# A change to a kernel

A Trainium2 kernel in Tile. Each change is traced through the code before it is run; then its result is given, and at the end why.

## The inputs

From the reference program:

~~~python
D_MODEL = 1024
BATCH = 1
SEQ = 1024
DEPTH = 2
GRID_W = 64
CTX_LEN = 256
N_BRANCH = 4
BRANCH_W = D_MODEL // 4
HEAD_DIM = 64
NA_HEADS = BRANCH_W // HEAD_DIM
WIN_H = 8
WIN_W = 16
MLA_HEADS = 4
MLA_NOPE = 64
MLA_ROPE = 32
MLA_V = BRANCH_W // MLA_HEADS
MLA_Q_LORA = 256
MLA_KV_LORA = 128
LRU_W = BRANCH_W
LRU_BLOCKS = 4
LRU_BW = LRU_W // LRU_BLOCKS
CONV_W = 4
LRU_C = 8.0
GQA_HEADS = BRANCH_W // HEAD_DIM
GQA_KV_HEADS = 2
ROPE_THETA = 10000.0
Q_BLOCK = 128
EPS = 1e-6
NA_SCALE = HEAD_DIM ** -0.5
MLA_SCALE = (MLA_NOPE + MLA_ROPE) ** -0.5
GQA_SCALE = HEAD_DIM ** -0.5
DEEPNORM_ALPHA = (2 * DEPTH) ** 0.25
DEEPNORM_BETA = (8 * DEPTH) ** -0.25
MIX_SPLITS = (BRANCH_W, BRANCH_W, BRANCH_W,
              MLA_Q_LORA, MLA_KV_LORA, MLA_ROPE,
              LRU_W,
              GQA_HEADS * HEAD_DIM, GQA_KV_HEADS * HEAD_DIM, GQA_KV_HEADS * HEAD_DIM)
MIX_COLS = sum(MIX_SPLITS)
SILU_COLS = N_BRANCH * BRANCH_W
MERGE_COLS = N_BRANCH * D_MODEL
~~~

The reference program's inputs, by name, type and shape:

~~~text
x: float32 [1, 1024, 1024]
c: float32 [1, 1024]
ctx: float32 [1, 256, 1024]
c_ctx: float32 [1024]
w_mod: float32 [2, 1024, 3072]
b_mod: float32 [2, 3072]
w_in: float32 [2, 1024, 7072]
na_rel_bias: float32 [2, 4, 15, 31]
mla_q_norm: float32 [2, 256]
mla_w_uq: float32 [2, 256, 384]
mla_kv_norm: float32 [2, 128]
mla_w_ukv: float32 [2, 128, 512]
lru_conv_w: float32 [2, 4, 256]
lru_conv_b: float32 [2, 256]
lru_w_a: float32 [2, 2, 4, 64, 64]
lru_b_a: float32 [2, 2, 256]
lru_w_x: float32 [2, 2, 4, 64, 64]
lru_b_x: float32 [2, 2, 256]
lru_lambda: float32 [2, 2, 256]
gqa_q_norm: float32 [2, 64]
gqa_k_norm: float32 [2, 64]
w_branch: float32 [2, 4, 256, 1024]
w_out: float32 [2, 1024, 1024]
ln_g: float32 [2, 1024]
ln_b: float32 [2, 1024]
~~~

## The kernel

This version passes the check below. Parts that the changes do not touch are left out, as marked.

~~~python
from contextlib import ExitStack
from functools import partial
import concourse.bass as bass
from concourse import mybir
from concourse._compat import with_exitstack
from concourse.masks import make_identity
F32 = mybir.dt.float32
F32R = mybir.dt.float32r
AF = mybir.ActivationFunctionType
ALU = mybir.AluOpType
AX = mybir.AxisListType
PSUM = bass.MemoryType.PSUM
DRAM = bass.MemoryType.DRAM
D = 1024
KC = D // 128
SEQ = 1024
CTX = 256
NT = SEQ + CTX
TT = NT // 128
CT = CTX // 128
EPS = 1e-6
ALPHA = 4.0 ** 0.25
NEG = -1.0e30
C_A, C_AV, C_M, C_L, C_G, C_Z, C_GATE = 0, 512, 768, 1184, 1440, 1952, 2976
E_LO, E_N = 1, 14
M_LO, M_N = 3, 9
V_ACT = 4
LAG = 2
M_PRE = 5
LN2_ACT = True
G_LAG = 1
X_ACT = (0, 2)
NORM = "da"
M_ORDER = (2, 3, 1, 0)
RATE_A = 3.0
W_A = 30
W_B = 26
NBIAS = (E_N + M_N) * 64
NA_KEYROW = [min(max(2 * j - 4, 0), 8) for j in range(8)]
NA_ROWS = [8, 8, 9, 9, 9, 9, 8, 8]
@with_exitstack
def hybrid_kernel(ctx: ExitStack, tc, a):
    nc = tc.nc
    pe, act, dve, pool, sp = nc.tensor, nc.scalar, nc.vector, nc.gpsimd, nc.sync
    const = ctx.enter_context(tc.tile_pool(name="const", bufs=1))
    big = ctx.enter_context(tc.tile_pool(name="big", bufs=1))
    wp = ctx.enter_context(tc.tile_pool(name="wp", bufs=10))
    sl = ctx.enter_context(tc.tile_pool(name="sl", bufs=12))
    tp = ctx.enter_context(tc.tile_pool(name="tp", bufs=2))
    sm = ctx.enter_context(tc.tile_pool(name="sm", bufs=6))
    lc = ctx.enter_context(tc.tile_pool(name="lc", bufs=2))
    dr = ctx.enter_context(tc.tile_pool(name="dr", bufs=2, space=DRAM))
    ps_mm = ctx.enter_context(tc.tile_pool(name="ps_mm", bufs=2, space=PSUM))
    ps_s = ctx.enter_context(tc.tile_pool(name="ps_s", bufs=3, space=PSUM))
    ps_t = ctx.enter_context(tc.tile_pool(name="ps_t", bufs=2, space=PSUM))
    ps_v = ctx.enter_context(tc.tile_pool(name="ps_v", bufs=1, space=PSUM))
    ids = [0]
    phase = ["start"]
    def nm(s):
        ids[0] += 1
        return f"{phase[0]}__{s}_{ids[0]}"
    def run(label, gen):
        weave((label, gen, 1))
    def weave(*streams):
        live = [[0, n, label, gen] for label, gen, n in streams]
        while live:
            s = min(live, key=lambda s: (s[0] + 0.5) / s[1])
            phase[0] = s[2]
            s[0] += 1
            if next(s[3], live) is live:
                live.remove(s)
    fill = {"gen": iter(()), "rate": 0.0, "due": 0.0}
    def tick(w=1.0):
        fill["due"] += w * fill["rate"]
        while fill["due"] >= 1.0:
            fill["due"] -= 1.0
            if next(fill["gen"], fill) is fill:
                fill["rate"] = fill["due"] = 0.0
    def chain(*parts):
        for label, gen in parts:
            while True:
                phase[0] = label
                if next(gen, parts) is parts:
                    break
                yield
    def mm():
        return ps_mm.tile([128, 512], F32, tag="mm", name=nm("mm"))
    def sbank():
        return ps_s.tile([128, 512], F32, tag="s", name=nm("s"))
    def tbank():
        return ps_t.tile([128, 512], F32, tag="t", name=nm("t"))
    turns = [0]
    def spare():
        turns[0] += 1
        tag = ("tmp", "ph", "tmp", "pl", "tmp", "ph", "pl")[turns[0] % 7]
        return tp.tile([128, 512], F32, tag=tag, name=nm("spare"), bufs=3 if tag == "tmp" else 2)
    def bank():
        turns[0] += 1
        return (mm, sbank, mm, sbank, sbank)[turns[0] % 5]()
    def slot(dt=F32, w=NT, s="sl"):
        return sl.tile([128, w], dt, tag="sl", name=nm(s))
    def tmp(w=512, dt=F32):
        return tp.tile([128, w], dt, tag="tmp", name=nm("tmp"), bufs=3)
    def small(w, s="sm"):
        return sm.tile([128, w], F32, tag=s, name=nm(s))
    ident = const.tile([128, 128], F32, name="ident")
    make_identity(nc, ident)
    mhalf = const.tile([128, 8], F32, name="mhalf")
    pool.memset(mhalf, -0.5)
    sc = const.tile([128, KC, 2], F32, name="sc")
    sp.dma_start(sc, a["cc"])
    sg = const.tile([128, KC, 2], F32, name="sg")
    act.activation(sg, sc, AF.Sigmoid)
    dve.tensor_mul(sc, sc, sg)
    def rope_tables(name, w, dst):
        t = dst.rearrange("p (a t w) -> p a t w", a=2, t=8)
        for i, c in enumerate("cs"):
            sp.dma_start(t[:, i], a[f"{name}_{c}"])
        return t[:, 0], t[:, 1]
    def bcast(dst, src_ap, n):
        sp.dma_start(dst, bass.AP(tensor=src_ap.tensor, offset=src_ap.offset, ap=[[0, 128], [1, n]]))
    def modulation(l, base, ncols, out, stage, sw):
        acc = ps_v.tile([128, 512], F32, tag="pv", name=nm("pm"))
        g = 4
        w_ = ncols // g
        n = ncols // 128
        bm = lc.tile([128, 16], F32, tag="bm", name=nm("bm"))
        sp.dma_start(bm[:, :n], a["b_mod"][l, :, base // 128:base // 128 + n])
        for k in range(KC):
            for h in range(ncols // sw):
                w = stage()
                c0 = base + h * sw
                sp.dma_start(w, a["w_mod"][l, k * 128:(k + 1) * 128, c0:c0 + sw])
                for j in range(sw // w_):
                    q = 32 * (h * sw // w_ + j)
                    pe.matmul(acc[q:q + 2, :w_], sc[:, k, :], w[:, j * w_:(j + 1) * w_],
                              start=k == 0, stop=k == KC - 1)
                yield
        tps = tbank()
        for j in range(g):
            row = tmp()
            act.copy(row[0:2, :w_], acc[32 * j:32 * j + 2, :w_])
            for i in range(w_ // 128):
                c = j * (w_ // 128) + i
                pe.transpose(tps[:, 2 * c:2 * c + 2], row[0:2, i * 128:(i + 1) * 128], ident[0:2, 0:2])
        mc = lc.tile([128, 2, 16], F32, tag="modc", name=nm("modc"), bufs=4)
        dve.tensor_tensor(mc[:, :, :n].rearrange("p s n -> p n s"),
                          tps[:, :2 * n].rearrange("p (n s) -> p n s", s=2),
                          bm[:, :n, None].to_broadcast([128, n, 2]), ALU.add)
        if n == 16:
            dve.tensor_scalar(mc[:, :, 8:16], mc[:, :, 8:16], 1.0, None, ALU.add)
        out["m"] = mc
        yield
    def rsqrt_cols(dst, src, mul):
        pool.tensor_scalar(dst, src, mul, EPS, ALU.mult, ALU.add)
        pool.tensor_tensor(dst, dst, mhalf[:, :dst.shape[-1]], ALU.pow)
    def row_stats(src):
        st = sm.tile([128, 2, 6], F32, tag="bnst", name=nm("bnst"))
        for i in range(2):
            dve.bn_stats(st[:, i, :], src[:, i * 512:(i + 1) * 512])
        mv = small(2, "mv")
        dve.bn_aggr(mv, st)
        rs = small(1, "rs")
        rsqrt_cols(rs, mv[:, 1:2], 1.0)
        return mv[:, 0:1], rs
    def layer_norm(x, on_act):
        mean, rs = row_stats(x)
        if on_act:
            nb = small(1, "nb")
            dve.scalar_tensor_tensor(nb, mean, -1.0, rs, ALU.mult, ALU.mult)
            act.activation(x, x, AF.Identity, bias=nb, scale=rs)
        else:
            dve.tensor_scalar(x, x, mean, rs, ALU.subtract, ALU.mult)
    def xm_tile(t, xn, mc, xh, xl):
        s = 1 if t < CT else 0
        ts = slice(t * 128, (t + 1) * 128)
        for h in range(2):
            pt = tbank()
            v = tmp()
            for i in range(4):
                k = 4 * h + i
                pe.transpose(pt[:, i * 128:(i + 1) * 128], xn[:, k * 128:(k + 1) * 128], ident)
            for i in range(4):
                k = 4 * h + i
                o, src = v[:, i * 128:(i + 1) * 128], pt[:, i * 128:(i + 1) * 128]
                if i < V_ACT:
                    act.activation(o, src, AF.Identity, bias=mc[:, s, k:k + 1], scale=mc[:, s, 8 + k:9 + k])
                else:
                    dve.tensor_scalar(o, src, mc[:, s, 8 + k:9 + k], mc[:, s, k:k + 1], ALU.mult, ALU.add)
            v3 = v.rearrange("p (k t) -> p k t", k=4)
            hi_lo(xh[:, 4 * h:4 * h + 4, ts], xl[:, 4 * h:4 * h + 4, ts], v3)
    def split_w(raw, shape):
        n = 1
        for d in shape[1:]:
            n *= d
        hi = wp.tile([128, 512], F32R, tag="whi", name=nm("whi"))
        lo = wp.tile([128, 512], F32R, tag="wlo", name=nm("wlo"))
        act.copy(hi[:, :n], raw[:, :n])
        dve.tensor_sub(lo[:, :n], raw[:, :n], hi[:, :n])
        if len(shape) == 3:
            return (hi[:, :n].rearrange("p (a b) -> p a b", a=shape[1]),
                    lo[:, :n].rearrange("p (a b) -> p a b", a=shape[1]))
        return hi[:, :n], lo[:, :n]
    def load_w(src, shape):
        n = 1
        for d in shape[1:]:
            n *= d
        raw = wp.tile([128, 512], F32, tag="wraw", name=nm("wraw"), bufs=2)
        dst = raw[:, :n]
        if len(shape) == 3:
            dst = dst.rearrange("p (a b) -> p a b", a=shape[1])
        sp.dma_start(dst, src)
        return split_w(raw, shape)
    def load_rows(w2, c0, n):
        return [load_w(w2[k * 128:(k + 1) * 128, c0:c0 + n], [128, n]) for k in range(KC)]
    def load_rows2(w2, c0):
        return [load_w(w2[k * 128:(k + 1) * 128, c0:c0 + 512], [128, 512]) for k in range(2)]
    def load_chunk(w2, c0, nk=KC):
        out = []
        for k0 in range(0, nk, 4):
            kk = min(4, nk - k0)
            hi, lo = load_w(w2[k0 * 128:(k0 + kk) * 128, c0:c0 + 128].rearrange("(k p) n -> p k n", p=128),
                            [128, kk, 128])
            out += [(hi[:, i, :], lo[:, i, :]) for i in range(kk)]
        return out
    def mm_a(ps, xs, ws, n0, n1, first=True, last=True):
        nk = len(ws)
        for k in range(nk):
            (xh, xl), (wh, wl) = xs(k), ws[k]
            pe.matmul(ps, xh, wh[:, n0:n1], start=first and k == 0, stop=False)
            pe.matmul(ps, xh, wl[:, n0:n1], start=False, stop=False)
            pe.matmul(ps, xl, wh[:, n0:n1], start=False, stop=last and k == nk - 1)
    def mm_b(ps, ws, xs, first=True, last=True):
        nk = len(ws)
        for k in range(nk):
            (wh, wl), (xh, xl) = ws[k], xs(k)
            pe.matmul(ps, wh, xh, start=first and k == 0, stop=False)
            pe.matmul(ps, wh, xl, start=False, stop=False)
            pe.matmul(ps, wl, xh, start=False, stop=last and k == nk - 1)
    def hi_lo(hi, lo, src):
        act.copy(hi, src)
        dve.tensor_sub(lo, src, hi)
    def layer(l, xh, xl, need_ctx, gate, finish, side, ahead=None):
        w_in = a["w_in"][l]
        q0t = 0 if need_ctx else CT
        groups = [(0, 256), (256, 512), (768, 512)]
        qgroups = groups if need_ctx else groups[1:]
        x0 = q0t * 128
        QS = slice(x0, NT)
        def xs_t(t):
            ts = slice(t * 128, (t + 1) * 128)
            return lambda k: (xh[:, k, ts], xl[:, k, ts])
        def xs_g(g):
            gs = slice(g[0], g[0] + g[1])
            return lambda k: (xh[:, k, gs], xl[:, k, gs])
        def dram(shape, dt, s):
            return dr.tile(shape, dt, tag=s, name=nm(s))
        qk_a = dram([2, 4, 128, NT], F32, "qka")
        qk_m = dram([2, 6, 128, NT], F32, "qkm")
        qk_g = dram([2, 3, 128, NT], F32, "qkg")
        v_a = dram([NT, 4, 128], F32, "va")
        v_m = dram([NT, 4, 128], F32, "vm")
        v_g = dram([NT, 2, 128], F32, "vg")
        gate_d = dram([KC, 128, NT], F32, "gates")
        u_d = [dram([2, 128, NT], F32, f"u{i}") for i in range(4)]
        def put_t(dst, t, first, src, rows=128):
            n = len(src)
            pt = tbank()
            for i, s in enumerate(src):
                r = s.shape[-1]
                pe.transpose(pt[:r, i * 128:(i + 1) * 128], s, ident)
            hi = tp.tile([128, 4, 128], F32R, tag="ph", name=nm("th"), bufs=2)
            lo = tp.tile([128, 4, 128], F32R, tag="pl", name=nm("tl"), bufs=2)
            p3 = pt.rearrange("p (a b) -> p a b", a=4)
            hi_lo(hi[:rows, :n, :], lo[:rows, :n, :], p3[:rows, :n, :])
            ts = slice(t * 128, (t + 1) * 128)
            for d, s in enumerate((hi, lo)):
                sp.dma_start(dst[d, first:first + n, :rows, ts].rearrange("c p t -> p c t"),
                             s.bitcast(F32)[:rows, :n, :])
        def put_v(dst, t, src3):
            n = src3.shape[1]
            vt = tp.tile([128, 4, 128], F32R, tag="ph", name=nm("vt"), bufs=2)
            hi_lo(vt[:, :n, :64], vt[:, :n, 64:], src3)
            sp.dma_start(dst[t * 128:(t + 1) * 128], vt.bitcast(F32)[:, :n, :])
        def rope(y, t2, h, e, cs, sn, t):
            w = 4 * e
            d4 = t2.rearrange("p (h f r e) -> p h f r e", h=h, f=2, r=2)
            y4 = y.rearrange("p h (f r e) -> p h f r e", f=2, r=2)
            s4 = sn[:, t - CT, :].rearrange("p (f r e) -> p f r e", f=2, r=2)
            for r in range(2):
                dve.tensor_mul(d4[:, :, :, r, :], y4[:, :, :, 1 - r, :],
                               s4[:, None, :, r, :].to_broadcast([128, h, 2, e]))
            dve.tensor_mul(y, y, cs[:, t - CT, None, :].to_broadcast([128, h, w]))
            dve.tensor_add(y, y, t2.rearrange("p (h w) -> p h w", h=h))
        def project(ws, first_col, n, take=mm):
            for t in range(TT - 2):
                ps = take()
                c0 = first_col(t)
                mm_a(ps[:, c0:n], xs_t(t), ws, c0, n)
                yield t, ps
            c0 = first_col(TT - 2)
            last = [(t, mm()) for t in range(TT - 2, TT)]
            for k in range(KC):
                for t, ps in last:
                    xs = xs_t(t)
                    mm_a(ps[:, c0:n], lambda j: xs(k), ws[k:k + 1], c0, n, k == 0, k == KC - 1)
            yield from last
        def g_steps():
            if ahead:
                next(ahead)
            tab = slot(w=1152, s="gtab")
            gains = tab[:, 1024:].rearrange("p (s e) -> p s e", s=2)
# ... lines 313 to 317 left out
            def first_col(t):
                if ahead:
                    for _ in range(4 if t < 2 else 2):
                        next(ahead, None)
                return 0 if t >= q0t else 256
            for t, ps in project(wg, first_col, 512, bank):
# ... lines 324 to 328 left out
                sq = tp.tile([128, 512], F32, tag="q", name=nm("sq"), bufs=2)
                act.activation(sq[:, c0:384], ps[:, c0:384], AF.Square)
                ss = small(6, "ss")
                dve.tensor_reduce(ss[:, h0:], sq[:, c0:384].rearrange("p (h e) -> p h e", e=64), AX.X, ALU.add)
                rsqrt_cols(ss[:, h0:], ss[:, h0:], 1.0 / 64)
                put_v(v_g, t, ps[:, 384:512].rearrange("p (h e) -> p h e", e=64))
                y = tmp()
                y3 = y[:, c0:384].rearrange("p (h e) -> p h e", e=64)
                dve.tensor_mul(y3, ps[:, c0:384].rearrange("p (h e) -> p h e", e=64),
# ... lines 338 to 344 left out
                if len(late) > G_LAG:
                    put_t(*late.pop(0))
                yield
            for p in late:
                put_t(*p)
        def put_u(i, c, y):
            w = load_chunk(w_in, C_Z + 256 * i + 128 * c)
            for g in qgroups:
                gs = slice(g[0], g[0] + g[1])
                ps = mm()
                mm_b(ps[:, :g[1]], w, xs_g(g))
                s = tmp()
                act.activation(s[:, :g[1]], ps[:, :g[1]], AF.Sigmoid)
                dve.tensor_mul(s[:, :g[1]], ps[:, :g[1]], s[:, :g[1]])
                dve.tensor_mul(y[:, gs], y[:, gs], s[:, :g[1]])
            sp.dma_start(u_d[i][c, :, QS], y[:, QS])
        def lru_steps():
            cols = lc.tile([128, 22], F32, tag="lrucols", name=nm("lrucols"), bufs=1)
            sp.dma_start(cols, a["lru_cols"][l])
            cw, cb, ba, bx, lam = cols[:, 0:8], cols[:, 8:10], cols[:, 10:14], cols[:, 14:18], cols[:, 18:22]
            f = [lc.tile([128, 4], F32, tag=f"sp{i}", name=nm("sp"), bufs=1) for i in range(5)]
            dve.tensor_scalar(f[0], lam, -1.0, None, ALU.mult)
            dve.tensor_tensor(f[1], f[0], lam, ALU.min)
            act.activation(f[1], f[1], AF.Exp)
            dve.tensor_scalar(f[2], f[1], 2.0, None, ALU.add)
            dve.reciprocal(f[2], f[2])
# ... lines 371 to 379 left out
            ca = lc.tile([128, 4], F32, tag="ca", name=nm("ca"), bufs=1)
            cn = lc.tile([128, 4], F32, tag="cn", name=nm("cn"), bufs=1)
            dve.tensor_scalar(ca, f[0], -8.0, None, ALU.mult)
            dve.tensor_scalar(cn, f[0], 8.0, None, ALU.mult)
            for c in range(2):
                wx = load_chunk(w_in, C_L + 128 * c)
                x = slot(s="lrux")
                for g in groups:
                    ps = sbank()
                    mm_b(ps[:, :g[1]], wx, xs_g(g))
                    act.copy(x[:, g[0]:g[0] + g[1]], ps[:, :g[1]])
                    yield
                xc = slot(s="lruc")
                dve.tensor_scalar(xc, x, cw[:, c * 4 + 2:c * 4 + 3], cb[:, c:c + 1], ALU.mult, ALU.add)
                for j, d in ((0, -2), (1, -1), (3, 1)):
                    for s0, s1 in ((0, CTX), (CTX, NT)):
                        o = slice(s0 - min(d, 0), s1 - max(d, 0))
                        i = slice(s0 + max(d, 0), s1 + min(d, 0))
                        dve.scalar_tensor_tensor(xc[:, o], x[:, i], cw[:, c * 4 + j:c * 4 + j + 1], xc[:, o],
                                                 ALU.mult, ALU.add)
                xch, xcl = slot(F32R, s="lruh"), slot(F32R, s="lrul")
                hi_lo(xch, xcl, xc)
                yield
                yield
                hs = []
                raw = wp.tile([128, 512], F32, tag="wraw", name=nm("wraw"), bufs=2)
# ... lines 406 to 411 left out
                gh = tp.tile([128, 4, 128], F32R, tag="q", name=nm("gh"), bufs=2)
                gl = tp.tile([128, 4, 128], F32R, tag="q", name=nm("gl"), bufs=2)
                hi_lo(gh, gl, raw.rearrange("p (n e) -> p n e", e=128))
                for d in range(2):
                    ri = []
                    for gi, bias in enumerate((ba, bx)):
                        wh, wl = gh[:, 2 * d + gi, :], gl[:, 2 * d + gi, :]
                        o = slot(s="lrug")
                        for g in groups:
                            gs = slice(g[0], g[0] + g[1])
                            ps = sbank()
                            mm_b(ps[:, :g[1]], [(wh, wl)], lambda k: (xch[:, gs], xcl[:, gs]))
                            act.activation(o[:, gs], ps[:, :g[1]], AF.Sigmoid, bias=bias[:, 2 * d + c:2 * d + c + 1])
                        ri.append(o)
                        yield
                    r, i = ri
                    dc = slice(2 * d + c, 2 * d + c + 1)
                    th = slot(s="lrut")
                    dve.tensor_mul(i, i, xc)
                    act.activation(th, r, AF.Tanh, scale=cn[:, dc])
                    act.activation(r, r, AF.Exp, scale=ca[:, dc])
                    h = slot(s="lruo")
                    dve.tensor_mul(h, r, r)
                    dve.scalar_tensor_tensor(th, h, 1.0, th, ALU.add, ALU.mult)
                    act.activation(th, th, AF.Sqrt)
                    dve.tensor_mul(i, i, th)
                    if d == 0:
# ... lines 439 to 446 left out
                    hs.append(h)
                    yield
                dve.tensor_add(hs[0][:, QS], hs[0][:, QS], hs[1][:, QS])
                put_u(2, c, hs[0])
                yield
        later = []
        def defer(f, keep):
            later.append(f)
            while len(later) > keep:
                later.pop(0)()
        def attend(h, y, units, loadq, scores, vt):
            o = 64 * (h % 2)
            for qts, blocks in units:
                qs = loadq(qts[0] * 128, 128 * len(qts))
                pts = []
                for qi, qt in enumerate(qts):
                    pts.append(scores(qs, qt, qi))
                    tick()
                defer(partial(values, o, y, qts, blocks, pts, vt), 1)
                yield
        def values(o, y, qts, blocks, pts, vt):
            nq = 128 * len(qts)
            pv = ps_v.tile([128, 256], F32, tag="pv", name=nm("pv"))
            nb = len(blocks)
            def turn(b0):
                bl = blocks[b0:b0 + 2]
                tb = tbank()
                for bi, (vb, col, n) in enumerate(bl):
                    for qi in range(len(qts)):
                        c = bi * 256 + qi * 128
                        pe.transpose(tb[:n, c:c + 128], pts[qi][:, col:col + n], ident)
                ph = tp.tile([128, 512], F32R, tag="ph", name=nm("ph"), bufs=2)
                pl = tp.tile([128, 512], F32R, tag="pl", name=nm("pl"), bufs=2)
# ... lines 480 to 482 left out
                else:
                    for bi, (vb, col, n) in enumerate(bl):
                        w = slice(256 * bi, 256 * bi + 256)
                        hi_lo(ph[:n, w], pl[:n, w], tb[:n, w])
                return b0, bl, ph, pl
            def product(b0, bl, ph, pl):
                for bi, (vb, col, n) in enumerate(bl):
                    w = slice(256 * bi, 256 * bi + nq)
                    first, last = b0 + bi == 0, b0 + bi == nb - 1
                    pe.matmul(pv[:, :nq], vt[:n, vb, :], ph[:n, w], start=first, stop=False)
                    pe.matmul(pv[:, :nq], vt[:n, vb, :], pl[:n, w], start=False, stop=last)
            st = None
            for b0 in range(0, nb, 2):
# ... lines 496 to 500 left out
            product(*st)
            lo = tmp()
            act.copy(lo[o:o + 64, :nq], pv[64 - o:128 - o, :nq])
            t0 = qts[0] * 128
            dve.tensor_add(y[o:o + 64, t0:t0 + nq], pv[o:o + 64, :nq], lo[o:o + 64, :nq])
        def softmax(pt, mx, ns, spans, scale, qi):
            nb = small(1, "nb")
            dve.tensor_reduce(nb, mx[:, :ns], AX.X, ALU.max, negate=True)
            if scale != 1.0:
                dve.tensor_scalar(nb, nb, scale, None, ALU.mult)
# ... lines 511 to 529 left out
        def dense_units():
            u = [((0, 1), [(b, b * 128, 128) for b in range(CT)])] if need_ctx else []
            full = [(b, b * 128, 128) for b in range(TT)]
            return u + [((CT + 2 * j, CT + 2 * j + 1), full) for j in range(4)]
# ... lines 534 to 551 left out
        def load_q(d, blk, r0, t0, nq, rope=None):
            t = tp.tile([128, 3, 256], F32R, tag="q", name=nm("q"), bufs=2)
            tf = t.bitcast(F32)
            for i in range(2):
                sp.dma_start(tf[:, i, :nq], d[i, blk, r0:r0 + 64, t0:t0 + nq][None].to_broadcast([2, 64, nq]))
                if rope:
                    sp.dma_start(tf[64 * i:64 * i + 64, 2, :nq],
                                 d[i, rope[0], rope[1]:rope[1] + 32, t0:t0 + nq][None].to_broadcast([2, 32, nq]))
            return t
        def load_k(d, blk, r0):
            t = slot(F32R, s="ks")
            sp.dma_start(t.bitcast(F32), d[:, blk, r0:r0 + 64, :])
            return t
        def load_v(d, h):
            t = slot(F32R, s="vs").rearrange("p (b e) -> p b e", e=128)
            sp.dma_start(t.bitcast(F32), d[:, h, :].rearrange("(b p) e -> p b e", p=128))
            return t
        def g_att():
            kd = None
            for h in range(4):
                if h % 2 == 0:
                    kd = load_k(qk_g, 2, 64 * (h // 2))
                    vt = load_v(v_g, h // 2)
                    y = slot(s="y")
                yield from attend(h, y, dense_units(), lambda t0, nq: load_q(qk_g, h // 2, 64 * (h % 2), t0, nq),
                       dense_scores([kd, kd], 0.125), vt)
                if h % 2:
                    defer(partial(put_u, 3, h // 2, y), 2)
        pre = []
        def m_load():
# ... lines 582 to 594 left out
            for src, n in ((a["mla_w_uq"][l, 0:128], 384), (a["mla_w_uq"][l, 128:256], 384), (a["mla_w_ukv"][l], 512)):
                raw = wp.tile([128, 512], F32, tag="wraw", name=nm("wraw"), bufs=2)
# ... lines 597 to 606 left out
        def m_steps():
            gm, mrope_c, mrope_s, wraws, wu = pre[0]
            wm = [split_w(r, [128, 416]) for r in wraws]
            def first(t, ps):
                has_q = t >= q0t
                sq = tmp()
                ss = small(2, "ss2")
                y = tmp()
                act.activation(sq[:, 256:384], ps[:, 256:384], AF.Square, accum_out=ss[:, 1:2])
                if has_q:
                    act.activation(sq[:, :256], ps[:, :256], AF.Square, accum_out=ss[:, 0:1])
                    pool.tensor_scalar(ss[:, 0:1], ss[:, 0:1], 1.0 / 256, EPS, ALU.mult, ALU.add)
                pool.tensor_scalar(ss[:, 1:2], ss[:, 1:2], 1.0 / 128, EPS, ALU.mult, ALU.add)
                j = 0 if has_q else 1
                pool.tensor_tensor(ss[:, j:], ss[:, j:], mhalf[:, j:2], ALU.pow)
                kr = tp.tile([128, 32], F32, tag="kr", name=nm("kr"), bufs=3)
                act.copy(kr, ps[:, 384:416])
                if has_q:
                    dve.scalar_tensor_tensor(y[:, :256], ps[:, :256], ss[:, 0:1], gm[:, :256], ALU.mult, ALU.mult)
# ... lines 626 to 630 left out
            def second(t, has_q, y, kr):
                b0 = 0 if has_q else 2
                pt = tbank()
                for b in range(b0, 3):
                    pe.transpose(pt[:, b * 128:(b + 1) * 128], y[:, b * 128:(b + 1) * 128], ident)
                ch = tp.tile([128, 512], F32R, tag="ph", name=nm("ch"), bufs=2)
                cl = tp.tile([128, 512], F32R, tag="pl", name=nm("cl"), bufs=2)
# ... lines 638 to 641 left out
                if has_q:
                    pq = sbank()
                    mm_a(pq[:, :384], blk, wu[:2], 0, 384)
                    q3 = pq[:, :384].rearrange("p (h e) -> p h e", e=96)
                    act.copy(qk[:, :256].rearrange("p (h e) -> p h e", e=64), q3[:, :, :64])
                    qr = qk[:, 256:384].rearrange("p (h e) -> p h e", e=32)
                    act.copy(qr, q3[:, :, 64:])
                    if t >= CT:
                        rope(qr, t2, 4, 8, mrope_c, mrope_s, t)
                pk = sbank()
                mm_a(pk, lambda k: blk(2), wu[2:], 0, 512)
                k3 = pk.rearrange("p (h e) -> p h e", e=128)
                act.copy(kn.rearrange("p (h e) -> p h e", e=64), k3[:, :, :64])
                put_v(v_m, t, k3[:, :, 64:])
                return t, has_q, qk, kn, kr
            def third(t, has_q, qk, kn, kr):
                if has_q:
                    put_t(qk_m, t, 0, [qk[:, c:c + 128] for c in (0, 128, 256)])
                put_t(qk_m, t, 3, [kn[:, :128], kn[:, 128:256]])
                put_t(qk_m, t, 5, [kr], rows=32)
            st1 = st2 = None
            products = project(wm, lambda t: 0 if t >= q0t else 256, 416)
            for t in range(TT + 2):
                n1 = first(*next(products)) if t < TT else None
                n2 = second(*st1) if st1 else None
                if st2:
                    third(*st2)
                st1, st2 = n1, n2
                yield
        def m_att():
            kr = slot(F32R, s="krs")
            for r in range(4):
                sp.dma_start(kr.bitcast(F32)[32 * r:32 * r + 32, :], qk_m[r % 2, 5, :32, :])
            for h in range(4):
# ... lines 676 to 679 left out
                def loadq(t0, nq):
                    return load_q(qk_m, h // 2, 64 * (h % 2), t0, nq, (2, 32 * h))
                yield from attend(h, y, dense_units(), loadq, dense_scores([kd, kd, kr], 96.0 ** -0.5), vt)
                if h % 2:
                    defer(partial(put_u, 1, h // 2, y), 2)
        def a_steps():
            wa = load_rows(w_in, C_A, 512)
            prev = None
            for t, ps in project(wa, lambda t: 0 if t >= q0t else 256, 512):
                c0 = 0 if t >= q0t else 256
                y = tmp()
                act.copy(y[:, c0:], ps[:, c0:])
                if prev:
                    put_t(*prev)
                prev = qk_a, t, c0 // 128, [y[:, c:c + 128] for c in range(c0, 512, 128)]
                yield
            put_t(*prev)
            wv = load_rows(w_in, C_AV, 256)
            for t, ps in project(wv, lambda t: 0, 256):
                put_v(v_a, t, ps[:, :256].rearrange("p (h e) -> p h e", e=64))
                yield
        def a_att():
            for h in range(4):
# ... lines 703 to 711 left out
                def loadq(t0, nq):
                    return load_q(qk_a, h // 2, 64 * (h % 2), t0, nq)
                if need_ctx:
                    yield from attend(h, y, dense_units()[:1], loadq, dense_scores([kd, kd], 0.125), vt)
                def scores(qs, qt, qi):
                    j = qt - CT
                    row0, rows = NA_KEYROW[j], NA_ROWS[j]
                    base = NA_KEYROW[j - qi]
                    span = 704 if rows == 9 else 512
                    off = 64 * (row0 - base)
                    pt = slot(w=960, s="pa")
                    qsl = [qs[:, i, qi * 128:(qi + 1) * 128] for i in range(2)]
                    s0 = row0 - 2 * j + 7
                    bias = bm if rows == 9 else be
                    bo = (s0 - (M_LO if rows == 9 else E_LO)) * 64
                    mx = small(3, "mx")
                    if rows == 9:
                        if off:
                            pool.memset(pt[:, :off], 0.0)
                        if off + 576 < span:
                            pool.memset(pt[:, off + 576:span], 0.0)
                    n0 = 320 if rows == 9 else 512
                    n1 = rows * 64 - n0
                    k0 = CTX + row0 * 64
                    sa, sb = sbank(), sbank()
                    for i in range(2):
                        pe.matmul(sa[:, :n0], qsl[i], kd[:, k0:k0 + n0], start=i == 0, stop=i == 1)
                    for i in range(2):
                        pe.matmul(sb[:, :256], qsl[i], kd[:, :256], start=i == 0, stop=i == 1)
                    if n1:
                        for i in range(2):
                            pe.matmul(sb[:, 256:256 + n1], qsl[i], kd[:, k0 + n0:k0 + n0 + n1], start=i == 0, stop=i == 1)
                    p0 = off
                    dve.tensor_tensor_reduce(pt[:, p0:p0 + n0], sa[:, :n0], bias[:, bo:bo + n0], 1.0, NEG,
# ... lines 746 to 752 left out
                    dve.tensor_scalar(pt[:, span:span + 256], sb[:, :256], 1.0, None, ALU.mult, ALU.max,
                                      accum_out=mx[:, 1:2])
                    spans = [(0, span + 256)] if rows == 8 else [(p0, p0 + 576), (span, span + 256)]
                    softmax(pt, mx, ns, spans, 0.125, qi)
                    return pt
                units = []
                for j in (0, 6, 2, 4):
# ... lines 760 to 764 left out
                    units.append(((CT + j, CT + j + 1), blocks))
                yield from attend(h, y, units, loadq, scores, vt)
                if h % 2:
                    defer(partial(put_u, 0, h // 2, y), 2)
        def gates():
            for c in range(KC):
                w = load_chunk(w_in, C_GATE + M_ORDER[3] * D + c * 128)
                for g in qgroups:
                    gs = slice(g[0], g[0] + g[1])
                    ps = mm()
                    xs = xs_g(g)
                    for k in range(0, KC, 2):
                        mm_b(ps[:, :g[1]], w[k:k + 2], lambda j: xs(k + j), k == 0, k == KC - 2)
                        if k < KC - 2:
                            yield
                    s = tmp()
                    act.copy(s[:, :g[1]], ps[:, :g[1]])
                    sp.dma_start(gate_d[c, :, gs], s[:, :g[1]])
                    yield
        run(f"g_proj{l}", g_steps())
        weave(("", chain((f"m_proj{l}", m_steps()), (f"a_proj{l}", a_steps())), W_A),
              ("", chain((f"lru{l}", lru_steps()), (f"g_att{l}", g_att())), W_B + 4 * len(dense_units())))
        rate = 4 * (KC - 1) * len(qgroups) / (len(dense_units()) * 28 + RATE_A * 92)
# ... lines 788 to 791 left out
        defer(lambda: None, 0)
        acc = [None] * KC
        def load_u(i):
            uh, ul = [], []
            for c in range(2):
                th, tl = slot(F32R, s="uh"), slot(F32R, s="ul")
                for g in qgroups:
                    gs = slice(g[0], g[0] + g[1])
                    t = tmp(g[1])
                    sp.dma_start(t, u_d[i][c, :, gs])
                    hi_lo(th[:, gs], tl[:, gs], t)
                uh.append(th)
                ul.append(tl)
            return uh, ul
        def merge():
            for bi, i in enumerate(M_ORDER[:3]):
                uh, ul = load_u(i)
                for c in range(KC):
                    w = load_chunk(w_in, C_GATE + i * D + c * 128)
                    wb = load_chunk(a["w_branch"][l, i], c * 128, 2)
                    if bi == 0:
                        acc[c] = slot(s="acc")
                    for g in qgroups:
                        gs = slice(g[0], g[0] + g[1])
                        pm = mm()
                        mm_b(pm[:, :g[1]], w, xs_g(g))
                        sgm = tmp()
                        act.activation(sgm[:, :g[1]], pm[:, :g[1]], AF.Sigmoid)
                        pb = sbank()
                        mm_b(pb[:, :g[1]], wb, lambda k: (uh[k][:, gs], ul[k][:, gs]))
                        if bi == 0:
                            dve.tensor_mul(acc[c][:, gs], pb[:, :g[1]], sgm[:, :g[1]])
                        else:
                            dve.tensor_mul(sgm[:, :g[1]], pb[:, :g[1]], sgm[:, :g[1]])
                            dve.tensor_add(acc[c][:, gs], acc[c][:, gs], sgm[:, :g[1]])
                        yield
        weave((f"merge{l}", merge(), 72), (f"mod{l}", side, 67))
        phase[0] = f"last{l}"
        gd = dram([2, D], F32, "gate")
        for s in range(2):
            sp.dma_start(gd[s].rearrange("(k p) -> p k", p=128), gate["m"][:, s, :KC])
        i = M_ORDER[3]
        uh, ul = load_u(i)
        wb = [load_rows2(a["w_branch"][l, i], h * 512) for h in range(2)]
        for _ in fill["gen"]:
            pass
        wo = [[], []]
        for c in range(KC):
            cs = slice(c % 4 * 128, c % 4 * 128 + 128)
            for g in qgroups:
                gs = slice(g[0], g[0] + g[1])
                sgm = spare()
                sp.dma_start(sgm[:, :g[1]], gate_d[c, :, gs])
                act.activation(sgm[:, :g[1]], sgm[:, :g[1]], AF.Sigmoid)
                pb = bank()
                mm_b(pb[:, :g[1]], [(wh[:, cs], wl[:, cs]) for wh, wl in wb[c // 4]],
                     lambda k: (uh[k][:, gs], ul[k][:, gs]))
                dve.tensor_mul(sgm[:, :g[1]], pb[:, :g[1]], sgm[:, :g[1]])
                pool.tensor_add(acc[c][:, gs], acc[c][:, gs], sgm[:, :g[1]])
                hi_lo(xh[:, c, gs], xl[:, c, gs], acc[c][:, gs])
            wo[0].append(load_w(a["w_out"][l, c * 128:(c + 1) * 128, :512], [128, 512]))
        for k in range(KC):
            raw = wp.tile([128, 512], F32, tag="wraw", name=nm("wraw"), bufs=2)
            sp.dma_start(raw, a["w_out"][l, k * 128:(k + 1) * 128, 512:])
            w2 = slot(F32R, s="wo")
            hi_lo(w2[:, :512], w2[:, 512:1024], raw)
            wo[1].append((w2[:, :512], w2[:, 512:1024]))
        phase[0] = f"outp{l}"
        gain = [[wp.tile([128, 512], F32, tag=tag, name=nm(src)) for _ in range(2)]
                for tag, src in (("whi", "ln_g"), ("wlo", "ln_b"))]
        for src, ts in zip(("ln_g", "ln_b"), gain):
            for h in range(2):
                bcast(ts[h], a[src][l, h * 512:(h + 1) * 512], 512)
        gt, pairs = None, []
        for t in range(q0t, TT):
            if gt is None or t == CT:
                gt = [tp.tile([128, 512], F32, tag="q", name=nm("gt"), bufs=2) for _ in range(2)]
                for h in range(2):
                    bcast(gt[h], gd[1 if t < CT else 0, h * 512:(h + 1) * 512], 512)
            pairs.append((t, slot(w=D, s="Y")))
            if need_ctx and t == TT - 2:
                continue
            for h in range(2):
                hs = slice(h * 512, h * 512 + 512)
                for t, Y in pairs:
                    ps = bank()
                    mm_a(ps, xs_t(t), wo[h], 0, 512)
                    xt = spare()
                    sp.dma_start(xt, finish.x_rows(t, hs))
                    dve.tensor_mul(Y[:, hs], ps, gt[h])
                    dve.scalar_tensor_tensor(Y[:, hs], xt, ALPHA, Y[:, hs], ALU.mult, ALU.add)
            while len(later) > LAG:
                later.pop(0)()
            for t, Y in pairs:
                mean, rs = row_stats(Y)
                for h in range(2):
                    yh = Y[:, h * 512:(h + 1) * 512]
                    dve.scalar_tensor_tensor(yh, yh, mean, gain[0][h], ALU.subtract, ALU.mult)
                    dve.scalar_tensor_tensor(yh, yh, rs, gain[1][h], ALU.mult, ALU.add)
                finish(t, Y, later)
            pairs = []
        while later:
            later.pop(0)()
    xh = big.tile([128, KC, NT], F32R, name="xh")
    xl = big.tile([128, KC, NT], F32R, name="xl")
    mc0, mc1, gate0, gate1 = {}, {}, {}, {}
    xns = [None] * TT
    def x_in(t):
        xns[t] = x = slot(w=D, s="x0")
        sp.dma_start(x, a["ctx"][t * 128:(t + 1) * 128] if t < CT else a["x"][(t - CT) * 128:(t - CT + 1) * 128])
    def x_norm(t):
        layer_norm(xns[t], t >= CT)
    def xm_group(t0, nt):
        s = 1 if t0 < CT else 0
        n = nt * 128
        ts = slice(t0 * 128, t0 * 128 + n)
        mc = mc0["m"]
        for k in range(KC):
            pt = tbank()
            for i in range(nt):
                pe.transpose(pt[:, i * 128:(i + 1) * 128], xns[t0 + i][:, k * 128:(k + 1) * 128], ident)
            v = tp.tile([128, 512], F32, tag="q", name=nm("v"), bufs=2)
            if k % 4 in X_ACT:
                act.activation(v[:, :n], pt[:, :n], AF.Identity, bias=mc[:, s, k:k + 1], scale=mc[:, s, 8 + k:9 + k])
            else:
                dve.tensor_scalar(v[:, :n], pt[:, :n], mc[:, s, 8 + k:9 + k], mc[:, s, k:k + 1], ALU.mult, ALU.add)
            hi_lo(xh[:, k, ts], xl[:, k, ts], v[:, :n])
            yield
    def start():
        for t in range(CT):
            x_in(t)
            x_norm(t)
        for _ in modulation(0, 0, 2048, mc0, lambda: slot(w=1024, s="wm"), 1024):
            pass
        for _ in xm_group(0, CT):
            pass
        yield
        for t in range(CT, TT):
            x_in(t)
        for t in range(CT, CT + 4):
            x_norm(t)
        yield from xm_group(CT, 4)
        for t in range(CT + 4, TT):
            x_norm(t)
        yield from xm_group(CT + 4, 4)
    x1 = dr.tile([SEQ, D], F32, name="x1", bufs=1)
    def raw_w():
        return tp.tile([128, 512], F32, tag="q", name=nm("wm"), bufs=2)
    def later_mods():
        yield from modulation(0, 2048, 1024, gate0, raw_w, 512)
        yield from modulation(1, 0, 2048, mc1, raw_w, 512)
        yield from modulation(1, 2048, 1024, gate1, raw_w, 512)
    def fin0(t, Y, later):
        if t >= CT:
            sp.dma_start(x1[(t - CT) * 128:(t - CT + 1) * 128, :], Y)
        layer_norm(Y, LN2_ACT)
        later.append(partial(xm_tile, t, Y, mc1["m"], xh, xl))
    def rows0(t, hs):
        return a["ctx"][t * 128:(t + 1) * 128, hs] if t < CT else a["x"][(t - CT) * 128:(t - CT + 1) * 128, hs]
    fin0.x_rows = rows0
    layer(0, xh, xl, True, gate0, fin0, later_mods(), start())
    def fin1(t, Y, later):
        sp.dma_start(a["out"][(t - CT) * 128:(t - CT + 1) * 128, :], Y)
    fin1.x_rows = lambda t, hs: x1[(t - CT) * 128:(t - CT + 1) * 128, hs]
    layer(1, xh, xl, False, gate1, fin1, iter(()))
def _constants(np):
    pos = np.arange(SEQ)
    rc = (pos // 64).astype(np.float32), (pos % 64).astype(np.float32)
    def table(d):
        inv = np.float32(10000.0) ** (-np.arange(0, d, 2, dtype=np.float32) / np.float32(d))
        cs, sn = [], []
        for p in rc:
            ang = p[:, None] * inv[None, :]
            c, s = np.cos(ang), np.sin(ang)
            cs += [c, c]
            sn += [-s, s]
        lay = lambda v: np.ascontiguousarray(np.concatenate(v, 1).reshape(8, 128, 2 * d).transpose(1, 0, 2))
        return lay(cs), lay(sn)
    p = np.arange(128)
    half, col = p // 64, p % 64
    kc = np.arange(64)
    start = np.clip(col - 8, 0, 48)
    inwin = (kc[None, :] >= start[:, None]) & (kc[None, :] < start[:, None] + 16)
    dc = kc[None, :] - col[:, None] + 15
    def index(slots, rows_ok):
        out = []
        for s in slots:
            dr = s - half
            ok = (dr >= 0) & (dr <= 14) & rows_ok(s)
            idx = dr[:, None] * 31 + dc
            out.append(np.where(ok[:, None] & inwin, idx, 15 * 31))
        return np.stack(out, 1)
    e = index(range(E_LO, E_LO + E_N), lambda s: np.full(128, True))
    m = index(range(M_LO, M_LO + M_N), lambda s: ((s - 7 - half) >= -4) & ((s - 7 - half) <= 3))
    return table(32), table(16), np.concatenate([e, m], 1).reshape(128, NBIAS)
def kernel(x, c, ctx, c_ctx, w_mod, b_mod, w_in, na_rel_bias, mla_q_norm, mla_w_uq, mla_kv_norm, mla_w_ukv,
           lru_conv_w, lru_conv_b, lru_w_a, lru_b_a, lru_w_x, lru_b_x, lru_lambda, gqa_q_norm, gqa_k_norm,
           w_branch, w_out, ln_g, ln_b):
    import numpy as np
    import concourse.bacc as bacc
    import concourse.tile as tile
    from concourse.bass_utils import run_bass_kernel_spmd
    f = lambda v: np.asarray(v)
    (rope_c, rope_s), (mrope_c, mrope_s), bidx = _constants(np)
    L = 2
# ... lines 997 to 1013 left out
    }
    nc = bacc.Bacc("TRN2", target_bir_lowering=False, num_devices=1)
    arrays, args = {}, {}
    for name, v in ins.items():
        v = np.ascontiguousarray(v)
        arrays[f"in_{name}_dram"] = v
        args[name] = nc.dram_tensor(f"in_{name}_dram", v.shape, mybir.dt.from_np(v.dtype), kind="ExternalInput").ap()
    args["out"] = nc.dram_tensor("out_0_dram", (SEQ, D), F32, kind="ExternalOutput").ap()
# ... lines 1022 to 1026 left out
~~~

## The check

Each version is built for the chip and then run in the instruction-level simulator with its race detector on. The run must end, and the outputs must be finite and agree with the reference within bounds. A version can fail by a data race, a semaphore race, a deadlock, NaN or inf, wrong values, a read of memory that it has not written, or a refusal by the build. The simulator fills memory that was never written with NaN and refuses most reads of bytes that still belong to an earlier tile. Tile gives a tile its slot at its first write; tiles of one tag take their slots in the order in which the code first writes them, while other ready work may be reordered; a deadlock over slots is found when the kernel is built.

## Change 1, to the kernel above

~~~diff
--- before.py
+++ after.py
@@ -136,13 +136,16 @@
                     pe.matmul(acc[q:q + 2, :w_], sc[:, k, :], w[:, j * w_:(j + 1) * w_],
                               start=k == 0, stop=k == KC - 1)
                 yield
+        rows = tp.tile([128, 512], F32, tag="q", name=nm("rows"), bufs=2)
+        for j in range(g):
+            act.copy(rows[32 * j:32 * j + 2, :w_], acc[32 * j:32 * j + 2, :w_])
+        yield
         tps = tbank()
         for j in range(g):
-            row = tmp()
-            act.copy(row[0:2, :w_], acc[32 * j:32 * j + 2, :w_])
+            p = slice(32 * j, 32 * j + 2)
             for i in range(w_ // 128):
                 c = j * (w_ // 128) + i
-                pe.transpose(tps[:, 2 * c:2 * c + 2], row[0:2, i * 128:(i + 1) * 128], ident[0:2, 0:2])
+                pe.transpose(tps[:, 2 * c:2 * c + 2], rows[p, i * 128:(i + 1) * 128], ident[p, p])
         mc = lc.tile([128, 2, 16], F32, tag="modc", name=nm("modc"), bufs=4)
         dve.tensor_tensor(mc[:, :, :n].rearrange("p s n -> p n s"),
                           tps[:, :2 * n].rearrange("p (n s) -> p n s", s=2),
~~~

### Trace

1. The diff, hunk by hunk (one hunk, in `modulation`).
- Added: tile `rows`, pool `tp`, tag "q", bufs=2, [128,512] F32; four ACT copies from `acc` (ps_v, tag "pv") partitions 32j..32j+1 into the same partitions of `rows`; a new `yield`.
- Removed: per-j `row = tmp()` and its copy.
- Altered: the transposes read `rows[p, ...]` and `ident[p, p]` with p = 32j:32j+2, output `tps[:, 2c:2c+2]` (ps_t, tag "t").

2. Coverage of `rows`. Call in `start`: ncols=2048, w_=512, sw=1024; h=0 gives q=0,32, h=1 gives q=64,96. For ncols=1024, sw=512: w_=256, two j per h, q=0,32,64,96 again. The copies write partitions 0-1, 32-33, 64-65, 96-97, columns :w_. The transposes read i*128:(i+1)*128 for i < w_//128, inside :w_, on those partitions. Every byte read is written under the name `rows` first.

3. Identity slice. `ident[32:34, 32:34]` is a diagonal block of the 128×128 identity, hence a 2×2 identity; likewise at 64 and 96. Both operands start on partition 32j. The Trainium skill, "TensorE: Matmul & The Clock Gate", states that the row tile position follows where the operands start in SBUF, at 0/32/64/96. Start partitions 0, 32, 64, 96 are on that list, so the operands are legal. ACT copying PSUM to SBUF at the same partitions is also legal.

4. Space. Tag "q" already holds [128,3,256] F32R tiles from `load_q`, 3 KiB per partition; `rows` is 2 KiB. No growth.

5. Slots of "q". In `later_mods`, `raw_w` draws weights from "q". For ncols=2048: 8×4 = 32 weight tiles, each read by its matmuls only. `rows` takes a slot at the first copy, which needs all the matmuls into `acc`, through the last (k=7) of group q=96. The slot it needs is freed by the second-to-last weight tile, whose matmuls need its DMA, `sc` and `acc`. `rows` is released after the transposes, which need a "t" slot. During the merge weave, `merge` uses mm, sbank, tmp, wp and slot, not "q" or "t". The next modulation's first weight tile takes the other slot and its second waits on `rows`; its `acc` ("pv", bufs=1) waits on the four copies only. In `start`, weights come from `slot`, and the `v` tiles of `xm_group` need `mc0`, which follows `rows`' readers. The chain runs forward; no cycle forms.

6. The extra yield. In `start`, `for _ in modulation(...): pass` swallows it, so the `next(ahead)` counts stay. In `later_mods` the yields were 8×2+1=17, 8×4+1=33, 17: total 67, matching `(f"mod{l}", side, 67)`. Now 18+34+18=70. `weave` runs each stream until exhausted, so 67 is only a pacing weight. `gate0["m"]`, `mc1["m"]` and `gate1["m"]` are set before `phase[0] = f"last{l}"`.

7. ACT reading `acc`. The four copies are one engine, in FIFO order, each after the matmuls into the bank, a cross-engine dependency that Tile orders with semaphores. Closed by the data dependency on `acc`.

8. PE writes into `tps`. Before: every transpose read `row[0:2]` and `ident[0:2, 0:2]`, all row tile 0. Now, for w_=512: j=0 gives c=0..3, columns 0:8, row tile 0; j=1 gives c=4..7, columns 8:16, row tile 32; j=2 columns 16:24, row tile 64; j=3 columns 24:32, row tile 96. For w_=256: columns 0:4, 4:8, 8:12, 12:16. `tps = tbank()` is one [128,512] F32 tile, 2 KiB per partition, one bank, and each output spans 128 partitions, all four quadrants.

9. Can transposes of j=0 and j=1 be in flight together on that bank? The TensorE page gives in-order start and end for matmuls, yet says matmuls in distinct row groups run concurrently, starting about 4 ns apart. The Trainium skill, "PSUM — Partial Sum Buffer", states that different row tiles may not access one bank at once, that software must synchronise them, and that disjoint columns of a bank × quadrant still collide.

10. Is there a wait between c=3 and c=4? They write disjoint columns, read disjoint partitions of `rows` and `ident`, and sit on one engine. Tile gives two TensorE instructions queue order only, which does not separate row tiles. The waits on the ACT copies order each transpose after its copy, not after the previous transpose's completion. No line orders them. The same holds at c=7→8 and c=11→12.

11. Downstream: `mc` reads `tps[:, :2*n]` with c = j*(w_//128)+i unchanged; the layout is as before.

12. Forecast. Coverage, slots, pacing and operand legality close. The remaining fault is steps 8-10: unsynchronised TensorE writes from row tiles 0, 32, 64, 96 into the single bank `tps`, first met in `modulation(0, 0, 2048, ...)` inside `start`. Expected: a PSUM bank conflict reported as a data race, though a build-time refusal of the same pattern is possible.

Verdict before the run: it fails with a data race (chance of passing: 22 in 100).

### Result

The version failed with a data race.

~~~text
PsumBankConflict: PSUM bank conflict (core 0): PE WRITE(g_proj0__t_39_210) and the earlier PE WRITE(g_proj0__t_39_210) both use PSUM bank 5, partitions 0-31, and nothing orders them: the earlier instruction is PE instruction #36 and engine PE is only synchronized with PE instructions through #32. PSUM collision: two Tensor Engine matmuls from different row tiles (stationary operands at SBUF partitions 0 and 32, tiling mode 32x128) write the same PSUM bank quadrant (partitions 0-127 and 0-127) without ordering. The PE array runs different row tiles of one tiling mode concurrently; on trn2 this is NRT error 1004 (PSUM_COLLISION) at 4 or more fp32 columns per matmul and silently wrong sums at 1-2 columns.
Prior Instruction I-214 :  PE Matmult out=[dt.float32@g_proj0__t_39_210_set+6:[[512, 128], [1, 2]]] in=[dt.float32@ident_90_set:[[128, 2], [1, 2]], dt.float32@g_proj0__rows_38_205_set+384:[[512, 2], [1, 128]]] start_tensor_calc=True stop_tensor_calc=True is_transpose=True tile_size=(32, 128) tile_position=(0, 0) 
Current Instruction I-215 :  PE Matmult wait:S[Activation_49]>=3 out=[dt.float32@g_proj0__t_39_210_set+8:[[512, 128], [1, 2]]] in=[dt.float32@ident_90_set+4128:[[128, 2], [1, 2]], dt.float32@g_proj0__rows_38_205_set+16384:[[512, 2], [1, 128]]] start_tensor_calc=True stop_tensor_calc=True is_transpose=True tile_size=(32, 128) tile_position=(32, 0) 
~~~

## Trying a fix

Steps 8 to 10 found it. I-214 (row tile 0, offset +6, c=3) and I-215 (row tile 32, offset +8, c=4) write g_proj0__t_39_210, PSUM bank 5; I-215 waits only for Activation_49. Each j needs its own PSUM tile, read before its slot returns.

~~~diff
--- before.py
+++ after.py
@@ -141,14 +141,15 @@
             act.copy(rows[32 * j:32 * j + 2, :w_], acc[32 * j:32 * j + 2, :w_])
         yield
-        tps = tbank()
+        mc = lc.tile([128, 2, 16], F32, tag="modc", name=nm("modc"), bufs=4)
+        m = w_ // 128
         for j in range(g):
             p = slice(32 * j, 32 * j + 2)
-            for i in range(w_ // 128):
-                c = j * (w_ // 128) + i
-                pe.transpose(tps[:, 2 * c:2 * c + 2], rows[p, i * 128:(i + 1) * 128], ident[p, p])
-        mc = lc.tile([128, 2, 16], F32, tag="modc", name=nm("modc"), bufs=4)
-        dve.tensor_tensor(mc[:, :, :n].rearrange("p s n -> p n s"),
-                          tps[:, :2 * n].rearrange("p (n s) -> p n s", s=2),
-                          bm[:, :n, None].to_broadcast([128, n, 2]), ALU.add)
+            js = slice(j * m, (j + 1) * m)
+            tps = tbank()
+            for i in range(m):
+                pe.transpose(tps[:, 2 * i:2 * i + 2], rows[p, i * 128:(i + 1) * 128], ident[p, p])
+            dve.tensor_tensor(mc[:, :, js].rearrange("p s n -> p n s"),
+                              tps[:, :2 * m].rearrange("p (n s) -> p n s", s=2),
+                              bm[:, js, None].to_broadcast([128, m, 2]), ALU.add)
         if n == 16:
             dve.tensor_scalar(mc[:, :, 8:16], mc[:, :, 8:16], 1.0, None, ALU.add)
~~~

Row tiles 0 and 32 write the two banks of tag "t". Row tile 64 reuses the first only after the DVE add has read it, and that add waits for row tile 0's transposes; row tile 96 likewise. The four column slices cover mc[:, :, :n] once. No space is added, and the extra "t" tiles form no cycle, since each add needs only its transposes and bm. The remaining risk is a second fault hidden by the first. Chance of passing: 90 in 100.

The patched version passed the check.

The pass confirms that a PSUM tile for each j cures the fault, and that the new slot order, the operands at 64 and 96 and the merged columns hold; the patched version was not run on a chip. "Each j needs its own PSUM tile" is too strong: an explicit order between row tiles would also do. The patch gives up the single add, and row tile 64 now waits for the first add.

## Why change 1 failed

The rule is in the Trainium skill, "PSUM — Partial Sum Buffer": different row tiles may not write one bank at once, and software must order them. Before the change, `row[0:2, ...]` and `ident[0:2, 0:2]` kept every transpose into `tps` on row tile 0, where in-order matmul execution suffices.

A chip would be harmed if the two overlap. These outputs are 2 columns wide, where message and skill page agree on silently wrong sums rather than error 1004 (not run on a chip).

The trace in hindsight. The forecast was right, and steps 8-10 decided it, with the c=3→4 boundary named. The failing run settles step 12's doubt: the build accepted the pattern and the race detector caught it. Step 10's claim on Tile's ordering had no printed line behind it; the lone ACT wait on the second transpose agrees with it. The patched version's pass bears out steps 2, 3 and 6, including the operands at 64 and 96. Its "t" tiles and column layout differ, so step 11 is tested only in that altered form; the boundaries c=7→8 and c=11→12 in one bank were not reported by any run.

To carry over. When a change moves the SBUF start partition of matmul or transpose operands (0 to 32, 64, 96), list each instruction's row tile, tiling mode and output bank: different row tiles of one tiling mode writing the same PSUM bank quadrant need an explicit order or separate PSUM tiles, even on disjoint columns.
